# A change to a kernel

A Trainium2 kernel in Tile. Each change is traced through the code before it is run; then its result is given, and at the end why.

## The inputs

From the reference program:

~~~python
D_MODEL = 1024
BATCH = 1
SEQ = 256
DEPTH = 2
CHUNK = 64
Q_BLOCK = 128
MEM_LEN = 256
GMLP_BLOCK = 128
A_GROUPS = 4
A_CH = 128
A_WIDTH = A_GROUPS * A_CH
B_HEADS = 4
B_HEAD_DIM = 128
B_WIDTH = B_HEADS * B_HEAD_DIM
C_HEADS = 4
C_QK_DIM = 64
C_V_DIM = 2 * C_QK_DIM
C_WIDTH = C_HEADS * C_V_DIM
D_GROUPS = 8
D_WIDTH = 512
CONV_W = 3
EVEN_IN = 2 * A_WIDTH + 3 * B_WIDTH + B_HEADS
ODD_IN = 2 * (2 * C_HEADS * C_QK_DIM) + C_WIDTH + 3 * D_WIDTH
EVEN_MIX = A_WIDTH + B_WIDTH
ODD_MIX = C_WIDTH + D_WIDTH
M_HEADS = 4
M_HEAD_DIM = D_MODEL // M_HEADS
D_FF = 2816
N_EXPERTS = 8
TOP_K = 2
D_FF_EXPERT = 3584
REL_BUCKETS = 32
REL_MAX_DIST = 128
EPS = 1e-6
N_EVEN = (DEPTH + 1) // 2
N_ODD = DEPTH // 2
kernel_name = 'hybrid_streaming_encoder_gmlp_fox_diffattn_shortconv_moe'
~~~

The reference program's inputs, by name, type and shape:

~~~text
x: float32 [1, 256, 1024]
mem: float32 [1, 256, 1024]
norm_mix: float32 [2, 1024]
norm_mem_q: float32 [2, 1024]
norm_mem_kv: float32 [2, 1024]
norm_ffn: float32 [2, 1024]
norm_final: float32 [1024]
even_w_in: float32 [1, 1024, 2564]
fox_b_f: float32 [1, 4]
gmlp_v_gain: float32 [1, 512]
gmlp_w_s: float32 [1, 4, 128, 128]
gmlp_b_s: float32 [1, 4, 128]
even_w_out: float32 [1, 1024, 1024]
odd_w_in: float32 [1, 1024, 3072]
diff_lambda_q1: float32 [1, 64]
diff_lambda_k1: float32 [1, 64]
diff_lambda_q2: float32 [1, 64]
diff_lambda_k2: float32 [1, 64]
diff_subln_gain: float32 [1, 512]
conv_w: float32 [1, 3, 512]
odd_w_out: float32 [1, 1024, 1024]
rel_bias: float32 [32, 4]
mem_w_q: float32 [2, 1024, 1024]
mem_w_kv: float32 [2, 1024, 2048]
mem_w_o: float32 [2, 1024, 1024]
ffn_w_gate: float32 [1, 1024, 2816]
ffn_w_up: float32 [1, 1024, 2816]
ffn_w_down: float32 [1, 2816, 1024]
router_w: float32 [1, 1024, 8]
moe_w_gate: float32 [1, 8, 1024, 3584]
moe_w_up: float32 [1, 8, 1024, 3584]
moe_w_down: float32 [1, 8, 3584, 1024]
~~~

## The kernel

This version passes the check below. Parts that the changes do not touch are left out, as marked.

~~~python
import math
from contextlib import ExitStack
import numpy as np
import concourse.bass as bass
import concourse.tile as tile
from concourse import mybir
from concourse.masks import make_identity
from concourse._compat import with_exitstack
F32 = mybir.dt.float32
F32R = mybir.dt.float32r
I32 = mybir.dt.int32
AF = mybir.ActivationFunctionType
OP = mybir.AluOpType
AX = mybir.AxisListType
PSUM = bass.MemoryType.PSUM
DRAM = bass.MemoryType.DRAM
P = 128
D = 1024
KT = D // P
S = 256
EPS = 1e-6
NEG = -1.0e30
H = 4
# ... lines 24 to 33 stand in the diff
    m = np.zeros((32, 512), np.float32)
    for i in range(512):
        rel = i - 255
        n = abs(rel)
        if n < 8:
            b = n
        else:
            b = 7 + sum(n >= t for t in (8, 12, 16, 23, 32, 46, 64, 91))
# ... lines 42 to 48 stand in the diff
    rawp = ctx.enter_context(tc.tile_pool(name="raw", bufs=2))
    wp = ctx.enter_context(tc.tile_pool(name="wsplit", bufs=3))
    catp = ctx.enter_context(tc.tile_pool(name="cat", bufs=1))
    dp = ctx.enter_context(tc.tile_pool(name="dram", bufs=1, space=DRAM))
    psum = ctx.enter_context(ExitStack())
    mmp = psum.enter_context(tc.tile_pool(name="mm", bufs=2, space=PSUM))
    trp = psum.enter_context(tc.tile_pool(name="tr", bufs=2, space=PSUM))
    accp = psum.enter_context(tc.tile_pool(name="acc", bufs=4, space=PSUM))
    x = [xp.tile([P, D], F32, tag=f"x{t}", name=f"x{t}") for t in range(2)]
    ident = cp.tile([P, P], F32, tag="ident", name="ident")
    make_identity(nc, ident)
    mhalf = cp.tile([P, 4], F32, tag="mhalf", name="mhalf")
    nc.gpsimd.memset(mhalf, -0.5)
    def bcast(ap1d_tensor, offset, dims):
        return bass.AP(tensor=ap1d_tensor.tensor, offset=ap1d_tensor.offset + offset, ap=[[0, P]] + dims)
    pools = {"raw": [(rawp, "raw")], "w": [wp], "split": WSPLIT}
    cnt = {"raw": 0, "w": 0}
    gate = []
    chain = {}
    def behind(*names):
        st = ExitStack()
        for nm in names:
            st.enter_context(tc.issue_after(chain[nm].ins))
        return st
    def pick(kind):
        lst = pools[kind]
# ... lines 75 to 77 left out
    def load_raw(src, a, b, parts=1):
        p, tag = pick("raw")
        r = p.tile([P, a, b], F32, tag=tag, name="raw")
        m = a // parts
        for i in range(parts):
            with behind(*gate):
                chain["dma"] = nc.sync.dma_start(r[:, i * m:(i + 1) * m, :], src[:, i * m:(i + 1) * m, :])
            gate.clear()
        return r
    def load_w(src, a, b, parts=1):
        r = load_raw(src, a, b, parts)
        p = pick("w")
        wh = p.tile([P, a, b], F32R, tag="wh", name="wh")
        wl = p.tile([P, a, b], F32R, tag="wl", name="wl")
        rf, hf, lf = (v.rearrange("p a b -> p (a b)") for v in (r, wh, wl))
        n = a * b // parts
        for part in range(parts):
            for i, c0, c1 in pools["split"]:
                sl = slice(part * n + c0 * n // 8, part * n + c1 * n // 8)
                if i == 0:
                    chain["wh"] = nc.scalar.activation(hf[:, sl], rf[:, sl], AF.Copy)
                elif i == 1:
                    chain["wl"] = nc.vector.tensor_sub(lf[:, sl], rf[:, sl], hf[:, sl].bitcast(F32))
                else:
                    nc.gpsimd.tensor_sub(lf[:, sl], rf[:, sl], hf[:, sl].bitcast(F32))
        return wh, wl
    def split_to(hi, lo, src):
        return (nc.scalar.activation(hi, src, AF.Copy),
                nc.vector.tensor_sub(lo, src, hi.bitcast(F32)))
    def mm3(jobs, w_left, first, last, bank=False):
        with ExitStack() as st:
            for i, (ps, ah, al, bh, bl) in enumerate(jobs):
                f = first and (i == 0 if bank else all(j[0] is not ps for j in jobs[:i]))
                mm = nc.tensor.matmul(ps, ah, bh, start=f, stop=False, skip_group_check=bank)
                if bank and i == 0:
                    st.enter_context(tc.issue_after(mm.ins))
                nc.tensor.matmul(ps, *((ah, bl) if w_left else (al, bh)), start=False, stop=False, skip_group_check=bank)
            for i, (ps, ah, al, bh, bl) in enumerate(jobs):
                e = last and all(j[0] is not ps for j in jobs[i + 1:])
                mm = nc.tensor.matmul(ps, *((al, bh) if w_left else (ah, bl)), start=False, stop=e, skip_group_check=bank)
        return mm
    def rstd_of(ss, n, w=1, out=None, eps=EPS):
        ms = sm.tile([P, w], F32, tag="ms", name="ms")
        nc.vector.tensor_scalar(ms, ss, 1.0 / n, eps, op0=OP.mult, op1=OP.add)
        rs = sm.tile([P, w], F32, tag="rs", name="rs") if out is None else out
        chain["Pool"] = nc.gpsimd.tensor_tensor(rs, ms, mhalf[:, :w], op=OP.pow)
        return rs
    def norm_rows(xt, g, dst):
        ss = sm.tile([P, 2], F32, tag="ss", name="ss")
        lo, hi = slice(0, D // 2), slice(D // 2, D)
# ... lines 128 to 130 left out
        rs = rstd_of(ss[:, 1:2], D, eps=ss[:, 0:1])
# ... lines 132 to 134 left out
    def out_proj(cat, w, order, hook=None):
        ch, cl = cat
        acc = [[accp.tile([P, 512], F32, tag="acc", name="acc") for _ in range(2)] for _ in range(2)]
        def step(i, t, w2):
            wh, wl = w2
# ... lines 140 to 145 left out
        for i in range(2):
            w2 = piece(i)
            for t in range(2):
                step(i, t, w2)
        last = [piece(2), piece(3)]
# ... lines 151 to 156 left out
    def add_resid(acc, tiles=(0, 1)):
        for t in tiles:
            for n in range(2):
                sl = x[t][:, n * 512:(n + 1) * 512]
                chain["resid"] = nc.vector.tensor_tensor(sl, sl, acc[t][n], op=OP.add)
    def cat_tiles():
        return (catp.tile([P, KT, S], F32R, tag="ch", name="ch"),
                catp.tile([P, KT, S], F32R, tag="cl", name="cl"))
# ... lines 165 to 170 left out
    def route_consts():
        wr = cp.tile([P, KT, NE], F32, tag="wr", name="wr")
        nc.gpsimd.dma_start(wr, io["router_w"][0].rearrange("(k p) n -> p k n", p=P))
        gc = cp.tile([P, KT], F32, tag="gc", name="gc")
        gcr = t4([KT, P], "gcr")
        nc.gpsimd.dma_start(gcr, io["norm_ffn"][1].rearrange("(k p) -> k p", p=P))
        gcp = trp.tile([P, KT], F32, tag="tr", name="gcp")
        nc.tensor.transpose(gcp, gcr, ident[0:KT, 0:KT])
        nc.vector.tensor_copy(gc, gcp)
        nc.vector.tensor_tensor(wr, wr, gc[:, :, None].to_broadcast([P, KT, NE]), op=OP.mult)
        tri = cp.tile([P, NE, NE], F32, tag="tri", name="tri")
        nc.gpsimd.memset(tri, 1.0)
        nc.gpsimd.affine_select(tri, tri, pattern=[[1, NE], [-1, NE]], compare_op=OP.is_gt, fill=0.0,
                                base=0, channel_multiplier=0)
        ustr = cp.tile([P, P], F32, tag="ustr", name="ustr")
        nc.gpsimd.memset(ustr, 1.0)
        nc.gpsimd.affine_select(ustr, ustr, pattern=[[1, P]], compare_op=OP.is_gt, fill=0.0,
                                base=0, channel_multiplier=-1)
        ones = cp.tile([P, P], F32, tag="ones", name="ones")
# ... lines 190 to 196 stand in the diff
        sm = pre.enter_context(tc.tile_pool(name="small", bufs=4))
        ec = pre.enter_context(tc.tile_pool(name="preconst", bufs=1))
        s4 = pre.enter_context(tc.tile_pool(name="s4", bufs=6))
        s6 = pre.enter_context(tc.tile_pool(name="s6", bufs=3))
        def bank(shape, name="mm"):
            return trp.tile(shape, F32, tag="tr", name=name)
        def t4(shape, name, dt=F32):
            return s4.tile(shape, dt, tag="s4", name=name)
        def load_gain(vec):
            g = pA.tile([P, D], F32, tag="gain", name="gain")
            nc.sync.dma_start(g, bcast(vec, 0, [[1, D]]))
            return g
        def transpose_into(xs, t, dh, dl, wide=False):
            for gidx in range(2):
# ... lines 211 to 214 left out
                for k in range(4):
                    kk = gidx * 4 + k
                    nc.tensor.transpose(ps[:, k, :], xs[:, kk * P:(kk + 1) * P], ident)
                sl = (slice(None), slice(gidx * 4, gidx * 4 + 4), slice(t * P, (t + 1) * P))
                split_to(dh[sl], dl[sl], ps)
        def xnorm_T(vec, src, kind, g0=None, wide=False):
            g = load_gain(vec) if g0 is None else g0
            dh = pA.tile([P, KT, S], F32R, tag=kind + "h", name=kind + "h")
            dl = pA.tile([P, KT, S], F32R, tag=kind + "l", name=kind + "l")
            for t in range(2):
                xs = ps2.tile([P, D], F32, tag="xs", name="xs")
                if kind == "m":
                    nc.sync.dma_start(xs, src[0, t * P:(t + 1) * P, :])
# ... lines 228 to 231 left out
                    rs = rstd_of(ss, D)
# ... lines 233 to 238 left out
        def proj_ws(act, w, ncols, c0, into=None):
            ah, al = act
            wh, wl = load_w(w[:, c0:c0 + 256].rearrange("(k p) n -> p k n", p=P), KT, 256)
            ps = mmp.tile([P, 2, S], F32, tag="mm", name="pws") if into is None else into
# ... lines 243 to 247 left out
        def proj_ts(act, w, c0):
            ah, al = act
            pss = [accp.tile([P, 512], F32, tag="acc", name="pts") for _ in range(2)]
            for half in range(2):
                wh, wl = load_w(w[half * 512:(half + 1) * 512, c0:c0 + 512].rearrange("(k p) n -> p k n", p=P), 4, 512)
# ... lines 253 to 267 left out
        def mem_norm(l):
            mem_kv["T"] = xnorm_T(io["norm_mem_kv"][l], io["mem"], "m", wide=l == 0)
            mem_kv["K"] = pA.tile([P, KT, S], F32, tag="K", name="K")
# ... lines 271 to 284 left out
        def mem_attend(l, xT, filler):
            K, V = mem_kv["K"], mem_kv["V"]
# ... lines 287 to 316 left out
            def transposed(h):
                tp = bank([P, 2, S], "mtp")
# ... lines 319 to 331 left out
                o = mmp.tile([P, 2, S], F32, tag="mm", name="mo")
# ... lines 333 to 345 left out
        row = pA.tile([1, D], F32, tag="gain", name="row")
# ... lines 347 to 349 left out
        first = [accp.tile([P, 512], F32, tag="acc", name="gp") for _ in range(2)]
# ... lines 351 to 355 left out
        with behind("Pool"):
# ... lines 357 to 366 left out
            nc.gpsimd.affine_select(sel, sel, pattern=[[-1, H], [0, P]], compare_op=OP.is_equal, fill=0.0,
                                    base=0, channel_multiplier=1)
# ... lines 369 to 372 left out
            nc.gpsimd.affine_select(cmask[:, P:S], cmask[:, P:S], pattern=[[-1, P]], compare_op=OP.is_ge, fill=NEG,
                                    base=0, channel_multiplier=1)
        def probs_T(L, h, name):
            tp = bank([P, 3, P], name)
# ... lines 377 to 381 left out
        def even_mixer(xT):
# ... lines 383 to 443 left out
            for h in range(H):
# ... lines 445 to 447 left out
                o = mmp.tile([P, S], F32, tag="mm", name="eo")
                hs = slice(h * P, (h + 1) * P)
# ... lines 450 to 461 left out
            for t in range(2):
# ... lines 463 to 467 left out
                rs = rstd_of(ss, 128, H)
# ... lines 469 to 488 left out
        def ffn(xT):
            xh, xl = xT
            hh, hl = cat_tiles()
            acc = [[accp.tile([P, 512], F32, tag="acc", name="acc") for _ in range(2)] for _ in range(2)]
            nch = DFF // 256
            def gate_up(c):
                gp = proj_ws(xT, io["ffn_w_gate"][0], 256, c * 256)
                up = proj_ws(xT, io["ffn_w_up"][0], 256, c * 256, bank([P, 2, S], "pwu"))
                sg = t4([P, 2, S], "fsg")
# ... lines 498 to 501 left out
            def down(c):
                wh, wl = load_w(io["ffn_w_down"][0][c * 256:(c + 1) * 256, :].rearrange("(k p) n -> p k n", p=P), 2, D)
# ... lines 504 to 557 left out
        def odd_mixer(xT, bias):
# ... lines 559 to 601 left out
            for h in range(H):
# ... lines 603 to 605 left out
                hs = slice(h * P, (h + 1) * P)
# ... lines 607 to 609 left out
            for t in range(2):
# ... lines 611 to 614 left out
                rs = rstd_of(ss, 128, H)
# ... lines 616 to 619 left out
                tp = bank([P, H, P], "ont")
# ... lines 621 to 623 left out
            for i in range(2):
                hT = t4([P, 2, S], "chT")
# ... lines 626 to 631 left out
                for f in range(2):
# ... lines 633 to 636 left out
                    nc.vector.scalar_tensor_tensor(c[:, f, 2:S], y[:, f, 0:S - 2], cw[:, 0, m:m + 1], c[:, f, 2:S],
                                                   op0=OP.mult, op1=OP.add)
                ps = proj_ws(xT, w, 256, 2048 + i * 256)
                nc.vector.tensor_tensor(c, c, ps, op=OP.mult)
                split_to(cat[0][:, 4 + 2 * i:6 + 2 * i, :], cat[1][:, 4 + 2 * i:6 + 2 * i, :], c)
            return out_proj(cat, io["odd_w_out"][0], (0, 1, 2, 3))
# ... lines 643 to 645 left out
        xT = xnorm_T(io["norm_mem_q"][0], x, "n")
# ... lines 647 to 653 left out
        add_resid(out_proj(cat, io["mem_w_o"][0], (0, 1, 2, 3)))
        if done(1):
            return
        xT = xnorm_T(io["norm_ffn"][0], x, "n")
        for i in range(2):
            mem_k_piece(1, i)
        bias = odd_consts()
        add_resid(ffn(xT))
        if done(2):
            return
        xT = xnorm_T(io["norm_mix"][1], x, "n")
        for i in range(2, 4):
            mem_k_piece(1, i)
        add_resid(odd_mixer(xT, bias))
        if done(3):
# ... lines 669 to 675 stand in the diff
        mA = moe.enter_context(tc.tile_pool(name="macts", bufs=1))
# ... lines 677 to 683 stand in the diff
        comb = mA.tile([P, 2, NE + 1], F32, tag="comb", name="comb")
        msk = mA.tile([P, 2, NE], F32, tag="msk", name="msk")
# ... lines 686 to 691 stand in the diff
        nc.gpsimd.dma_start(g, bcast(io["norm_ffn"][1], 0, [[1, D]]))
        se_first = m2.tile([P, 2, P], F32, tag="sg", name="se", bufs=1)
        first_gather = []
        def route(t, acc):
            add_resid(acc, (t,))
            ht = rht[:, t, :, :]
            for gidx in range(2):
                tp = mbank([P, 4, P], "rtp")
                for k in range(4):
                    kk = gidx * 4 + k
                    nc.tensor.transpose(tp[:, k, :], x[t][:, kk * P:(kk + 1) * P], ident)
                chain["ht"] = nc.scalar.activation(ht[:, gidx * 4:gidx * 4 + 4, :], tp, AF.Copy)
            lp = mmp.tile([P, NE], F32, tag="mm", name="rlp")
            for kk in range(KT):
                chain["lp"] = nc.tensor.matmul(lp, ht[:, kk, :], wr[:, kk, :], start=kk == 0, stop=kk == KT - 1)
            for n in range(2):
                sl = slice(n * 512, (n + 1) * 512)
                nc.gpsimd.tensor_tensor(hN[t][:, sl], x[t][:, sl], g[:, sl], op=OP.mult)
            ss = sm.tile([P, 2], F32, tag="ss", name="ss")
            junk = mA.tile([P, 512], F32, tag="y", name="junk")
            with behind("ht"):
                for n in range(2):
                    chain["ACT"] = nc.scalar.activation(junk, x[t][:, n * 512:(n + 1) * 512], AF.Square,
                                                        accum_out=ss[:, n:n + 1])
            nc.vector.tensor_tensor(ss[:, 0:1], ss[:, 0:1], ss[:, 1:2], op=OP.add)
            rstd_of(ss[:, 0:1], D, out=comb[:, t, NE:NE + 1])
            c1 = sm.tile([P, NE, NE], F32, tag="c1", name="c1", bufs=1)
            c2 = sm.tile([P, NE, NE], F32, tag="c2", name="c2", bufs=1)
            lg = lgs[:, t, :]
            nc.vector.tensor_copy(lg, lp)
            other = lg[:, None, :].to_broadcast([P, NE, NE])
            own = lg[:, :, None].to_broadcast([P, NE, NE])
            nc.vector.tensor_tensor(c2, other, own, op=OP.is_equal)
            nc.vector.tensor_tensor(c1, other, own, op=OP.is_gt)
            nc.vector.tensor_tensor(c2, c2, tri, op=OP.mult)
            nc.vector.tensor_tensor(c1, c1, c2, op=OP.add)
            nc.vector.tensor_reduce(rank[:, t, :], c1, axis=AX.X, op=OP.add)
            nc.vector.tensor_scalar(msk[:, t, :], rank[:, t, :], 1.5, None, op0=OP.is_lt)
            def gather(t, i):
                for k in range(4):
                    kk = i * 4 + k
                    nc.tensor.matmul(first_gather[i][:, k, :], hN[t][:, kk * P:(kk + 1) * P], se_first[:, t, :],
# ... lines 734 to 736 left out
                with behind("lp"):
                    gather(0, 0)
            pp = mmp.tile([P, NE], F32, tag="mm", name="pp")
            if t:
                nc.tensor.matmul(pp, ones, msk[:, 0, :], start=True, stop=False)
            chain["pp"] = nc.tensor.matmul(pp, ustr, msk[:, t, :], start=t == 0, stop=True)
            off = sm.tile([P, NE], F32, tag="off", name="off")
            nc.vector.tensor_scalar(off, msk[:, t, :], -1000.0, 1000.0, op0=OP.mult, op1=OP.add)
            nc.vector.tensor_tensor(pos[:, t, :], pp, off, op=OP.add)
            slots(se_first[:, t, :], t, 0)
            if t:
                with behind("pp"):
# ... lines 749 to 754 stand in the diff
                s0 = sm.tile([P, NE], F32, tag="s0", name="s0")
                s1 = sm.tile([P, NE], F32, tag="s1", name="s1")
                nc.vector.tensor_scalar(s0, rank[:, t, :], 0.0, None, op0=OP.is_equal)
                nc.vector.tensor_scalar(s1, rank[:, t, :], 1.0, None, op0=OP.is_equal)
                v0 = sm.tile([P, 2], F32, tag="v0", name="v0")
                tmp = sm.tile([P, 2, NE], F32, tag="rtmp", name="rtmp")
                nc.vector.tensor_tensor(tmp[:, 0, :], s0, lg, op=OP.mult)
                nc.vector.tensor_tensor(tmp[:, 1, :], s1, lg, op=OP.mult)
                nc.vector.tensor_reduce(v0, tmp, axis=AX.X, op=OP.add)
                ge = sm.tile([P, 2], F32, tag="ge", name="ge")
                nc.vector.tensor_tensor(ge[:, 0:1], v0[:, 1:2], v0[:, 0:1], op=OP.subtract)
                nc.scalar.activation(ge[:, 1:2], ge[:, 0:1], AF.Exp, scale=comb[:, t, NE:NE + 1])
                nc.vector.tensor_scalar(ge[:, 0:1], ge[:, 1:2], 1.0, None, op0=OP.add)
# ... lines 768 to 782 stand in the diff
            n = min(2, NE - e)
            se = m2.tile([P, 2, 2, P], F32R, tag="sg", name="sp", bufs=1)
            for t in range(2):
                for i in range(2):
                    slots(se[:, t, i, :], t, min(e + i, NE - 1))
            for q in range(4):
                if q < 2:
                    ps = mbank([P, 2, 2, P], "xg")
                else:
                    ps = accp.tile([P, 2, 2, P], F32, tag="acc", name="xg")
                for k in range(2):
                    kk = 2 * q + k
                    sl = slice(kk * P, (kk + 1) * P)
# ... lines 796 to 802 stand in the diff
            se = m2.tile([P, 2, P], F32, tag="sg", name="so", bufs=1)
            for t in range(2):
                slots(se[:, t, :], t, e)
            return se
        def slot_rstd(e):
            se = one_hot(e)
            tp = mbank([P, 1], "rsp")
            for t in range(2):
                nc.tensor.matmul(tp, se[:, t, :], comb[:, t, NE:NE + 1], start=t == 0, stop=t == 1)
            rs = m2.tile([P, 1], F32, tag="rs", name="rs")
            nc.vector.tensor_copy(rs, tp)
            return rs
        def slots_T(e):
            se = one_hot(e)
            tp = mbank([P, 2, P], "setp")
            for t in range(2):
                nc.tensor.transpose(tp[:, t, :], se[:, t, :], ident)
            st = m2.tile([P, 2, P], F32R, tag="st", name="st", bufs=1)
# ... lines 821 to 828 stand in the diff
            ready = list(ready)
            for w in (wg, wu):
                if res and between is not None:
                    with behind("PE"):
                        between()
# ... lines 834 to 853 stand in the diff
            hs = pool.tile([P, 2, 4, P], F32R, tag=tag, name="hs")
            hh, hl = hs[:, 0, :, :], hs[:, 1, :, :]
            chain["hh"], chain["hl"] = split_to(hh, hl, tp)
# ... lines 857 to 862 stand in the diff
        def split_y(yacc, n, pool=mA, tag="y"):
            y = pool.tile([P, 2, 512], F32R, tag=tag, name="y")
            split_to(y[:, 0, :], y[:, 1, :], yacc[n])
            return y
        def scatter(e, st, y, n):
            sl = slice(n * 512, (n + 1) * 512)
            for t in range(2):
                ps = mbank([P, 512], "sc")
                for i in range(2):
                    nc.tensor.matmul(ps, st[:, t, :], y[:, i, :], start=i == 0, stop=i == 1)
                nc.vector.scalar_tensor_tensor(x[t][:, sl], ps, comb[:, t, e:e + 1], x[t][:, sl],
                                               op0=OP.mult, op1=OP.add)
        acc = out_proj(cat, io["mem_w_o"][1], (0, 1, 2, 3), hook=route if stop is None else None)
        if stop is not None:
            add_resid(acc)
        if done(4):
            return
# ... lines 880 to 886 stand in the diff
        w_first = [gate_piece(wg, 0, 0, 0)]
        with behind("ACT", "DVE", "Pool"):
            w_first.append(gate_piece(wg, 0, 0, 1))
        pools["split"] = ((0, 0, 4), (0, 4, 8), (2, 0, 2), (2, 2, 4), (2, 4, 6), (2, 6, 8))
        with behind("wh"):
            w_first.append(gate_piece(wu, 0, 0, 0))
        pools["split"] = WSPLIT_MOE
        with behind("wh", "wl"):
            for i in range(2):
                hi, lo = (a[:, 1, i * 4:i * 4 + 4, :] for a in xg_all)
                chain["ACT"] = nc.scalar.activation(hi, first_gather[i], AF.Copy)
                chain["DVE"] = nc.vector.tensor_sub(lo, first_gather[i], hi.bitcast(F32))
        xh = [ps2.tile([P, D], F32R, tag="xs", name=f"xh{t}") for t in range(2)]
        def final_gain():
            p, tag = pick("raw")
            row = p.tile([1, D], F32, tag=tag, name="gfrow")
            nc.sync.dma_start(row, io["norm_final"].rearrange("(a n) -> a n", a=1))
            p, tag = pick("raw")
            gf = p.tile([P, D], F32, tag=tag, name="gf")
            for n in range(2):
                ps = accp.tile([P, 512], F32, tag="acc", name="gfp")
# ... lines 908 to 913 stand in the diff
                if e == NE - 1 and c == nch - 1:
                    gf = final_gain()
                def between():
                    nonlocal y, st, nrs
                    if c == 1 and e:
                        scatter(e - 1, st, y, 0)
                        y = split_y(pyacc, 1)
                    elif c == 4:
                        st = slots_T(e)
                    elif c == nch - 1 and e + 1 < NE:
                        nrs = slot_rstd(e + 1)
                if e == 0 and c == 0:
                    with behind("ACT", "DVE"):
                        gu = gate_up(e, c, xg, w_first)
                        rs = slot_rstd(0)
                else:
                    gu = gate_up(e, c, xg, between=between)
# ... lines 931 to 936 stand in the diff
                                split_to(xh[t], xl[:, t, :], x[t])
                if c == nch - 1 and e % 2 == 0 and e + 1 < NE:
# ... lines 939 to 945 stand in the diff
                    if c == 1 and e:
                        scatter(e - 1, st, y, 1)
                    if pc == nch - 1:
                        pyacc = nacc
# ... lines 950 to 965 stand in the diff
            lo, hi = slice(0, 512), slice(512, D)
            before(0)
            for t in range(2):
                nc.scalar.activation(yo[t][:, 1, lo], x[t][:, lo], AF.Square, accum_out=ss[t][:, 0:1])
                nc.gpsimd.tensor_tensor(yo[t][:, 0, lo], x[t][:, lo], gf[:, lo], op=OP.mult)
                nc.vector.tensor_scalar(ss[t][:, 0:1], ss[t][:, 0:1], 1.0 / D, EPS, op0=OP.mult, op1=OP.add)
            before(1)
            rs = []
            for t in range(2):
                nc.scalar.activation(yo[t][:, 1, hi], x[t][:, hi], AF.Square, accum_out=ss[t][:, 1:2])
                rs.append(rstd_of(ss[t][:, 1:2], D, eps=ss[t][:, 0:1]))
            for t in range(2):
                nc.scalar.activation(yo[t][:, 0, lo], yo[t][:, 0, lo], AF.Copy, scale=rs[t])
                nc.vector.scalar_tensor_tensor(yo[t][:, 0, hi], x[t][:, hi], rs[t], gf[:, hi], op0=OP.mult, op1=OP.mult)
                nc.sync.dma_start(out[0, t * P:(t + 1) * P, :], yo[t][:, 0, :])
        pe, pc, (hh, hl), yacc = prev
        with behind("hh", "hl"):
            w2 = down_w(pe, pc, 2)
        down(pc, (hh, hl), yacc, w2)
# ... lines 985 to 1001 stand in the diff
                    for t in range(2):
                        nc.vector.tensor_scalar(sr[:, t, :], se[:, t, :], comb[:, t, NE:NE + 1], None, op0=OP.mult)
                    xgo = catp.tile([P, KT, P], F32, tag="ch", name="xg_o")
                    for gidx in range(2):
                        ps = mbank([P, 4, P], "xg_ps")
                        for k in range(4):
                            kk = gidx * 4 + k
                            for t in range(2):
                                for i, xx in enumerate((xh[t], xl[:, t, :])):
                                    nc.tensor.matmul(ps[:, k, :], xx[:, kk * P:(kk + 1) * P].bitcast(F32), sr[:, t, :],
                                                     start=t == i == 0, stop=t == i == 1)
                            nc.vector.tensor_scalar(xgo[:, kk, :], ps[:, k, :], gc[:, kk:kk + 1], None, op0=OP.mult)
                    tp = mbank([P, 3, P], "st_ps")
                    for t in range(2):
                        nc.tensor.transpose(tp[:, t, :], se[:, t, :], ident)
                    for t in range(2):
                        nc.tensor.matmul(tp[:, 2, 0:1], se[:, t, :], comb[:, t, e:e + 1], start=t == 0, stop=t == 1)
                    st = m2.tile([P, 2, P], F32, tag="st", name="st_o", bufs=1)
                    nc.vector.tensor_copy(st, tp[:, 0:2, :])
                    gs = m2.tile([P, 1], F32, tag="rs", name="gs_o")
                    nc.vector.tensor_copy(gs, tp[:, 2, 0:1])
                    yo = [mmp.tile([P, 512], F32, tag="mm", name=f"yo{n}") for n in range(2)]
                    for c in range(nch):
# ... lines 1025 to 1031 stand in the diff
                                    nc.tensor.matmul(ps[:, f, :], raws[kk // 4][:, kk % 4, f * P:(f + 1) * P],
                                                     xgo[:, kk, :], start=kk == 0, stop=kk == KT - 1)
                            sgs.append(ps)
                        ho = m2.tile([P, 4, P], F32, tag="sg", name="ho", bufs=1)
                        nc.scalar.activation(ho, sgs[0], AF.Silu)
# ... lines 1037 to 1043 stand in the diff
                                    nc.tensor.matmul(yo[n], ho[:, kk, :], rw[:, k, n * 512:(n + 1) * 512],
                                                     start=c == 0 and kk == 0, stop=c == nch - 1 and kk == 3)
                    y = catp.tile([P, D], F32, tag="cl", name="y_o")
                    for n in range(2):
                        sl = slice(n * 512, (n + 1) * 512)
                        nc.vector.tensor_scalar(y[:, sl], yo[n], gs, None, op0=OP.mult)
                    for t in range(2):
                        for n in range(2):
                            sl = slice(n * 512, (n + 1) * 512)
                            ps = mbank([P, 512], "sc_o")
                            nc.tensor.matmul(ps, st[:, t, :], y[:, sl], start=True, stop=True)
                            nc.vector.tensor_tensor(x[t][:, sl], x[t][:, sl], ps, op=OP.add)
            finish(final_gain(), lambda n: None)
# ... lines 1057 to 1061 left out
def kernel(**inputs):
# ... lines 1063 to 1065 left out
    arrays, io = {}, {}
    for name in _INS:
        a = np.ascontiguousarray(inputs[name])
        arrays[f"in_{name}_dram"] = a
        io[name] = nc.dram_tensor(f"in_{name}_dram", a.shape, mybir.dt.from_np(a.dtype), kind="ExternalInput").ap()
    oh = rel_onehot()
    arrays["in_onehot_dram"] = oh
    io["onehot"] = nc.dram_tensor("in_onehot_dram", oh.shape, F32, kind="ExternalInput").ap()
    out = nc.dram_tensor("out_0_dram", (1, S, D), F32, kind="ExternalOutput").ap()
# ... lines 1075 to 1078 left out
~~~

## The check

Each version is built for the chip and then run in the instruction-level simulator with its race detector on. The run must end, and the outputs must be finite and agree with the reference within bounds. A version can fail by a data race, a semaphore race, a deadlock, NaN or inf, wrong values, a read of memory that it has not written, or a refusal by the build. The simulator fills memory that was never written with NaN and refuses most reads of bytes that still belong to an earlier tile. Tile gives a tile its slot at its first write; tiles of one tag take their slots in the order in which the code first writes them, while other ready work may be reordered; a deadlock over slots is found when the kernel is built.

## Change 1, to the kernel above

~~~diff
--- before.py
+++ after.py
@@ -24,10 +24,12 @@
 DFF = 2816
 DFFE = 3584
 NE = 8
-RAW2 = 3
+RAW2 = 4
 WSPLIT = ((0, 0, 4), (1, 0, 4), (0, 4, 8), (1, 4, 8))
 WSPLIT_MOE = ((0, 0, 4), (0, 4, 8), (1, 0, 8))
 CAP = 128
+SCAP = 64
+SMALL = (2, 4, 6)
 LAM_INIT = 0.8 - 0.6 * math.exp(-0.3)
 GELU_C = 2.0 * math.sqrt(2.0 / math.pi)
 def rel_onehot():
@@ -42,7 +44,7 @@
         m[b + (16 if rel > 0 else 0), i] = 1.0
     return m
 @with_exitstack
-def trunk_kernel(ctx: ExitStack, tc: tile.TileContext, io, out, stop=None, cap=CAP):
+def trunk_kernel(ctx: ExitStack, tc: tile.TileContext, io, out, stop=None):
     nc = tc.nc
     cp = ctx.enter_context(tc.tile_pool(name="const", bufs=1))
     xp = ctx.enter_context(tc.tile_pool(name="resid", bufs=1))
@@ -190,7 +192,13 @@
         nc.gpsimd.memset(ones, 1.0)
         iota = cp.tile([P, P], F32, tag="iota", name="iota")
         nc.gpsimd.iota(iota, pattern=[[1, P]], base=0, channel_multiplier=0, allow_small_or_imprecise_dtypes=True)
-        return wr, gc, tri, ustr, ones, iota
+        iota2 = cp.tile([P, 2, SCAP], F32, tag="iota2", name="iota2")
+        nc.gpsimd.iota(iota2, pattern=[[0, 2], [1, SCAP]], base=0, channel_multiplier=0,
+                       allow_small_or_imprecise_dtypes=True)
+        place = cp.tile([P, 4, 2], F32, tag="place", name="place")
+        nc.gpsimd.iota(place, pattern=[[1, 4], [4, 2]], base=0, channel_multiplier=0,
+                       allow_small_or_imprecise_dtypes=True)
+        return wr, gc, tri, ustr, ones, iota, iota2.rearrange("p a b -> p (a b)"), place.rearrange("p a b -> p (a b)")
     pA = ctx.enter_context(tc.tile_pool(name="acts", bufs=1))
     ps2 = ctx.enter_context(tc.tile_pool(name="xs", bufs=2))
     with ExitStack() as pre:
@@ -669,7 +677,7 @@
             return
         xT = xnorm_T(io["norm_mem_q"][1], x, "n")
         with behind("resid", "Pool"):
-            wr, gc, tri, ustr, ones, iota = route_consts()
+            wr, gc, tri, ustr, ones, iota, iota2, place = route_consts()
         mem_v_half(1, 0)
         cat = mem_attend(1, xT, lambda: mem_v_half(1, 1))
     with ExitStack() as moe:
@@ -677,7 +685,6 @@
         sm = moe.enter_context(tc.tile_pool(name="msmall", bufs=2))
         m2 = moe.enter_context(tc.tile_pool(name="macts2", bufs=2))
         raw2 = moe.enter_context(tc.tile_pool(name="raw2", bufs=RAW2))
-        wp2 = moe.enter_context(tc.tile_pool(name="wsplit2", bufs=1))
         def mbank(shape, name="mm"):
             return trp.tile(shape, F32, tag="tr", name=name)
         xl = mA.tile([P, 2, D], F32R, tag="xl", name="xl")
@@ -686,6 +693,10 @@
         pos = mA.tile([P, 2, NE], F32, tag="pos", name="pos")
         lgs = mA.tile([P, 2, NE], F32, tag="lgs", name="lgs")
         rank = mA.tile([P, 2, NE], F32, tag="rank", name="rank")
+        byp = mA.tile([P, 4, NE], F32, tag="byp", name="byp")
+        pm = mA.tile([P, NE, NE], F32, tag="pm", name="pm")
+        cint = mA.tile([1, NE + 1], I32, tag="cint", name="cint")
+        ids = [0] + [None] * (NE - 1)
         rht = pA.tile([P, 2, KT, P], F32, tag="V", name="rht")
         hN = [ps2.tile([P, D], F32, tag="xs", name=f"h{t}") for t in range(2)]
         g = pA.tile([P, D], F32, tag="gain", name="g")
@@ -749,6 +760,33 @@
                     gather(0, 1)
                 for i in range(2):
                     gather(1, i)
+        def places():
+            cc = mbank([P, NE], "cc")
+            for t in range(2):
+                nc.tensor.matmul(cc, ones, msk[:, t, :], start=t == 0, stop=t == 1)
+            key = sm.tile([P, NE], F32, tag="s0", name="key")
+            nc.vector.scalar_tensor_tensor(key, cc, float(NE), iota[:, 0:NE], op0=OP.mult, op1=OP.add)
+            nc.vector.memset(key[:, 0:1], -1.0)
+            c1 = sm.tile([P, NE, NE], F32, tag="c1", name="c1", bufs=1)
+            nc.vector.tensor_tensor(c1, key[:, None, :].to_broadcast([P, NE, NE]),
+                                    key[:, :, None].to_broadcast([P, NE, NE]), op=OP.is_lt)
+            rk = sm.tile([P, NE], F32, tag="s1", name="rk")
+            nc.vector.tensor_reduce(rk, c1, axis=AX.X, op=OP.add)
+            nc.vector.tensor_tensor(pm, rk[:, None, :].to_broadcast([P, NE, NE]),
+                                    place[:, :, None].to_broadcast([P, NE, NE]), op=OP.is_equal)
+            for i, src in enumerate((pos[:, 0, :], pos[:, 1, :], iota[:, 0:NE], cc)):
+                c2 = sm.tile([P, NE, NE], F32, tag="c2", name="c2", bufs=1)
+                nc.vector.tensor_tensor(c2, pm, src[:, None, :].to_broadcast([P, NE, NE]), op=OP.mult)
+                nc.vector.tensor_reduce(byp[:, i, :], c2, axis=AX.X, op=OP.add)
+            over = sm.tile([P, 2], F32, tag="v0", name="over")
+            nc.vector.tensor_reduce(over[:, 0:1], byp[:, 3, :], axis=AX.X, op=OP.max)
+            nc.vector.tensor_scalar(over[:, 1:2], byp[:, 3, SMALL[-1]:SMALL[-1] + 1], float(CAP - SCAP), None, op0=OP.add)
+            nc.vector.tensor_tensor(over[:, 0:1], over[:, 0:1], over[:, 1:2], op=OP.max)
+            nc.vector.tensor_copy(cint[:, 0:NE], byp[0:1, 2, :])
+            nc.vector.tensor_copy(cint[:, NE:NE + 1], over[0:1, 0:1])
+            for p in range(1, NE):
+                ids[p] = nc.values_load(cint[0:1, p:p + 1], engines=[mybir.EngineType.SP], min_val=0, max_val=NE - 1,
+                                        skip_runtime_bounds_check_because="an expert's number lies in 0..7")
         def gates():
             for t in range(2):
                 lg = lgs[:, t, :]
@@ -768,15 +806,24 @@
                 nc.vector.reciprocal(ge[:, 0:1], ge[:, 0:1])
                 nc.vector.tensor_tensor(ge[:, 1:2], ge[:, 1:2], ge[:, 0:1], op=OP.mult)
                 nc.vector.tensor_scalar(comb[:, t, 0:NE], s0, ge[:, 0:1], None, op0=OP.mult)
-                nc.vector.scalar_tensor_tensor(comb[:, t, 0:NE], s1, ge[:, 1:2], comb[:, t, 0:NE], op0=OP.mult, op1=OP.add)
+                nc.vector.scalar_tensor_tensor(s0, s1, ge[:, 1:2], comb[:, t, 0:NE], op0=OP.mult, op1=OP.add)
+                c2 = sm.tile([P, NE, NE], F32, tag="c2", name="c2", bufs=1)
+                nc.vector.tensor_tensor(c2, pm, s0[:, None, :].to_broadcast([P, NE, NE]), op=OP.mult)
+                nc.vector.tensor_reduce(comb[:, t, 0:NE], c2, axis=AX.X, op=OP.add)
         def slots(dst, t, e):
-            chain["DVE"] = nc.vector.tensor_scalar(dst, iota, pos[:, t, e:e + 1], None, op0=OP.is_equal)
-            if cap < P:
-                nc.vector.memset(dst.bitcast(F32)[..., cap:P], 0.0)
-        def gained(kk, dst, src):
-            dh, dl = (xg_all[i][:, dst, kk, :] for i in range(2))
-            chain["ACT"] = nc.scalar.activation(dh, src, AF.Copy, scale=gc[:, kk:kk + 1])
-            chain["DVE"] = nc.vector.scalar_tensor_tensor(dl, src, gc[:, kk:kk + 1], dh.bitcast(F32), op0=OP.mult, op1=OP.subtract)
+            at = byp[:, t, e:e + 1] if ids[1] is not None else pos[:, t, e:e + 1]
+            chain["DVE"] = nc.vector.tensor_scalar(dst, iota2 if e in SMALL else iota, at, None, op0=OP.is_equal)
+        def gained(kk, e, n, src):
+            dh, dl = (xg_all[i][:, 0:n, kk, :] for i in range(2))
+            g1 = gc[:, kk:kk + 1]
+            chain["ACT"] = nc.scalar.activation(dh, src, AF.Copy, scale=g1)
+            for i in range(n):
+                if e + i in SMALL:
+                    dst = hi = dh[:, i, SCAP:P]
+                    rows = src[:, i, SCAP:P]
+                else:
+                    dst, hi, rows = dl[:, i, :], dh[:, i, :], src[:, i, :]
+                chain["DVE"] = nc.vector.scalar_tensor_tensor(dst, rows, g1, hi.bitcast(F32), op0=OP.mult, op1=OP.subtract)
         def xg_of(i):
             return [a[:, i, :, :] for a in xg_all]
         def gather_pair(e):
@@ -796,7 +843,7 @@
                     for t in range(2):
                         nc.tensor.matmul(ps[:, k, :, :], xh[t][:, sl], se[:, t, :, :], start=t == 0, stop=False)
                         nc.tensor.matmul(ps[:, k, :, :], xl[:, t, sl], se[:, t, :, :], start=False, stop=t == 1)
-                    gained(kk, slice(0, n), ps[:, k, 0:n, :])
+                    gained(kk, e, n, ps[:, k, 0:n, :])
         wg, wu, wd = io["moe_w_gate"][0], io["moe_w_up"][0], io["moe_w_down"][0]
         nch = DFFE // 512
         def one_hot(e):
@@ -821,8 +868,15 @@
             nc.scalar.activation(st, tp, AF.Copy)
             return st
         def gate_piece(w, e, c, half):
-            return load_w(w[e, half * 512:(half + 1) * 512, c * 512:(c + 1) * 512]
+            return load_w(w[ids[e], half * 512:(half + 1) * 512, c * 512:(c + 1) * 512]
                           .rearrange("(k p) n -> p k n", p=P), 4, 512)
+        def mm2(jobs, first, last):
+            for which in range(2):
+                for i, (ps, a, *b) in enumerate(jobs):
+                    f = first and which == 0 and all(j[0] is not ps for j in jobs[:i])
+                    e = last and which == 1 and all(j[0] is not ps for j in jobs[i + 1:])
+                    mm = nc.tensor.matmul(ps, a, b[which], start=f, stop=e)
+            return mm
         def gate_up(e, c, xg, ready=(), between=None):
             xgh, xgl = xg
             res = []
@@ -834,20 +888,40 @@
                 ps = accp.tile([P, 512], F32, tag="acc", name="gu")
                 for half in range(2):
                     wh, wl = ready.pop(0) if ready else gate_piece(w, e, c, half)
-                    mm = mm3([(ps, xgh[:, half * 4 + k, :], xgl[:, half * 4 + k, :], wh[:, k, :], wl[:, k, :])
-                         for k in range(4)], False, half == 0, half == 1)
+                    if e in SMALL:
+                        mm = mm2([(ps, xgh[:, half * 4 + k, :], wh[:, k, :], wl[:, k, :]) for k in range(4)],
+                                 half == 0, half == 1)
+                    else:
+                        mm = mm3([(ps, xgh[:, half * 4 + k, :], xgl[:, half * 4 + k, :], wh[:, k, :], wl[:, k, :])
+                                  for k in range(4)], False, half == 0, half == 1)
                 res.append(ps)
                 chain["PE"] = mm
             return res
-        def gated(res, rs):
+        def gated(e, res, rs):
+            if e in SMALL:
+                sg = m2.tile([P, 2, 512], F32, tag="sgs", name="sgs", bufs=1)
+                for i in range(2):
+                    nc.scalar.activation(sg[:, i, :], res[i], AF.Copy, scale=rs)
+                return sg
             sg = m2.tile([P, 512], F32, tag="sg", name="sg", bufs=1)
             nc.scalar.activation(sg, res[0], AF.Silu, scale=rs)
             nc.vector.scalar_tensor_tensor(sg, res[1], rs, sg, op0=OP.mult, op1=OP.mult)
             return sg
         def down_w(e, c, parts=1):
-            return [load_w(wd[e, c * 512 + half * 256:c * 512 + half * 256 + 256, :]
+            return [load_w(wd[ids[e], c * 512 + half * 256:c * 512 + half * 256 + 256, :]
                            .rearrange("(k p) n -> p k n", p=P), 2, D, parts) for half in range(2)]
-        def to_hT(sg, pool=pA, tag="gain"):
+        def to_hT(e, sg, pool=pA, tag="gain"):
+            if e in SMALL:
+                tp = mbank([P, 2, 4, SCAP], "htp")
+                for i in range(2):
+                    for k in range(4):
+                        nc.tensor.matmul(tp[:, i, k, :], sg[:, i, k * P:(k + 1) * P], twice, start=True, stop=True)
+                h = m2.tile([P, 4, SCAP], F32, tag="hsm", name="hsm", bufs=1)
+                nc.scalar.activation(h, tp[:, 0, :, :], AF.Silu)
+                nc.vector.tensor_tensor(h, h, tp[:, 1, :, :], op=OP.mult)
+                hs = pool.tile([P, 4, P], F32R, tag=tag, name="hs")
+                chain["hh"], chain["hl"] = split_to(hs[:, :, 0:SCAP], hs[:, :, SCAP:P], h)
+                return hs, None
             tp = mbank([P, 4, P], "htp")
             for k in range(4):
                 nc.tensor.transpose(tp[:, k, :], sg[:, k * P:(k + 1) * P], ident)
@@ -857,6 +931,10 @@
             return hh, hl
         def down(c, hT, yacc, w2, ns=(0, 1)):
             hh, hl = hT
+            if hl is None:
+                return mm2([(yacc[n], hh[:, half * 2 + k, :], w2[half][0][:, k, n * 512:(n + 1) * 512],
+                             w2[half][1][:, k, n * 512:(n + 1) * 512])
+                            for half in range(2) for n in ns for k in range(2)], c == 0, c == nch - 1)
             return mm3([(yacc[n], hh[:, half * 2 + k, :], hl[:, half * 2 + k, :],
                   w2[half][0][:, k, n * 512:(n + 1) * 512], w2[half][1][:, k, n * 512:(n + 1) * 512])
                  for half in range(2) for n in ns for k in range(2)], False, c == 0, c == nch - 1)
@@ -880,7 +958,6 @@
         pools["raw"] = ([(rawp, "raw")] + [(pA, tag) for tag in ("mh", "ml", "nh", "nl", "K")]
                         + [(raw2, "raw")] * RAW2 + [(pA, "V"), (rawp, "raw")])
         cnt["raw"] = cnt["w"] = 0
-        pools["w"] = [wp] * 3 + [wp2]
         pools["split"] = WSPLIT_MOE
         xg_all = [catp.tile([P, 2, KT, P], F32R, tag=tg, name=tg) for tg in ("ch", "cl")]
         xg = xg_of(1)
@@ -908,6 +985,9 @@
                 nc.tensor.matmul(ps, ones[0:1, :], row[:, n * 512:(n + 1) * 512], start=True, stop=True)
                 nc.scalar.activation(gf[:, n * 512:(n + 1) * 512], ps, AF.Copy)
             return gf
+        twice = mA.tile([P, SCAP], F32, tag="twice", name="twice")
+        for i in range(2):
+            nc.gpsimd.tensor_copy(twice[i * SCAP:(i + 1) * SCAP, :], ident[i * SCAP:(i + 1) * SCAP, i * SCAP:(i + 1) * SCAP])
         prev = y = st = nrs = pyacc = gf = None
         for e in range(NE):
             for c in range(nch):
@@ -931,6 +1011,7 @@
                 if e == 0 and c in (1, 2):
                     with behind("wh", "wl"):
                         if c == 1:
+                            places()
                             gates()
                         else:
                             for t in range(2):
@@ -939,7 +1020,7 @@
                     gather_pair(e + 1)
                 if prev is not None:
                     w2 = down_w(*prev[:2])
-                sg = gated(gu, rs)
+                sg = gated(e, gu, rs)
                 if prev is not None:
                     pe, pc, phT, nacc = prev
                     down(pc, phT, nacc, w2)
@@ -950,16 +1031,9 @@
                         y = split_y(pyacc, 0)
                 if c == 0:
                     yacc = [mmp.tile([P, 512], F32, tag="mm", name=f"y{n}") for n in range(2)]
-                hT = to_hT(sg) if e + 1 < NE or c + 1 < nch else to_hT(sg, mA, "y")
+                hT = to_hT(e, sg) if e + 1 < NE or c + 1 < nch else to_hT(e, sg, mA, "y")
                 prev = (e, c, hT, yacc)
             xg, rs = xg_of(e % 2), nrs
-        cc = mbank([P, NE], "cc")
-        for t in range(2):
-            nc.tensor.matmul(cc, ones, msk[:, t, :], start=t == 0, stop=t == 1)
-        cmax = sm.tile([P, 1], F32, tag="cmax", name="cmax")
-        nc.vector.tensor_reduce(cmax, cc, axis=AX.X, op=OP.max)
-        cint = mA.tile([1, 1], I32, tag="cint", name="cint")
-        nc.vector.tensor_copy(cint, cmax[0:1, :])
         def finish(gf, before):
             yo = [pA.tile([P, 2, D], F32, tag=("ml", "V")[t], name="yo") for t in range(2)]
             ss = [sm.tile([P, 2], F32, tag="ss", name="ss") for _ in range(2)]
@@ -985,17 +1059,17 @@
         def last_scatter(n):
             scatter(pe, st, split_y(yacc, n, pA, ("gain", "K")[n]), n)
         finish(gf, last_scatter)
-        cv = nc.values_load(cint[0:1, 0:1], min_val=0, max_val=S,
+        cv = nc.values_load(cint[0:1, NE:NE + 1], min_val=0, max_val=S + CAP - SCAP,
                             skip_runtime_bounds_check_because="a count of 256 tokens lies in 0..256")
-        with tc.If(cv > cap):
+        with tc.If(cv > CAP):
             for e in range(NE):
-                for r0 in range(cap, S, P):
+                for r0 in range(SCAP if e in SMALL else CAP, S, P):
                     se = mA.tile([P, 2, P], F32, tag="y", name="se_o")
                     ws = min(P, S - r0)
                     if ws < P:
                         nc.vector.memset(se, 0.0)
                     po = sm.tile([P, 2], F32, tag="po", name="po")
-                    nc.vector.tensor_scalar(po, pos[:, :, e], float(-r0), None, op0=OP.add)
+                    nc.vector.tensor_scalar(po, byp[:, 0:2, e], float(-r0), None, op0=OP.add)
                     for t in range(2):
                         nc.vector.tensor_scalar(se[:, t, 0:ws], iota[:, 0:ws], po[:, t:t + 1], None, op0=OP.is_equal)
                     sr = m2.tile([P, 2, P], F32, tag="sg", name="sr_o", bufs=1)
@@ -1025,7 +1099,7 @@
                         sgs = []
                         for w in (wg, wu):
                             ps = accp.tile([P, 4, P], F32, tag="acc", name="gu_o")
-                            raws = [load_raw(w[e, half * 512:(half + 1) * 512, c * 512:(c + 1) * 512]
+                            raws = [load_raw(w[ids[e], half * 512:(half + 1) * 512, c * 512:(c + 1) * 512]
                                              .rearrange("(k p) n -> p k n", p=P), 4, 512) for half in range(2)]
                             for f in range(4):
                                 for kk in range(KT):
@@ -1037,7 +1111,7 @@
                         nc.vector.tensor_tensor(ho, ho, sgs[1], op=OP.mult)
                         for half in range(2):
                             rr = c * 512 + half * 256
-                            rw = load_raw(wd[e, rr:rr + 256, :].rearrange("(k p) n -> p k n", p=P), 2, D)
+                            rw = load_raw(wd[ids[e], rr:rr + 256, :].rearrange("(k p) n -> p k n", p=P), 2, D)
                             for k in range(2):
                                 kk = half * 2 + k
                                 for n in range(2):
~~~

### Trace

1. The diff by hunk.
- `RAW2` 3 to 4; `SCAP`, `SMALL` added; the `cap` argument dropped.
- `iota2` and `place` added to the const pool. `wp2` removed. `byp`, `pm`, `cint`, `ids` added.
- `places()`: tag `tr`, small tags `s0`, `s1`, `c1`, `c2`, `v0`; seven SP register loads.
- `gates` permutes `comb`; `slots`, `gained`, `gate_up`, `gated`, `to_hT`, `down` gain small-expert forms (tags `sgs`, `hsm`), `mm2` is added, and `gate_piece` and `down_w` index the weights by `ids[e]`.
- `pools["w"]` falls to `[wp]`; `pools["raw"]` grows with `RAW2`.
- `twice` added; the count block moves into `places`; the overflow block uses `byp`, `ids`, `SCAP`.

2. Does `place` give the intended order? Pattern `[[1, 4], [4, 2]]` flattens to 0,4,1,5,2,6,3,7. Expert 0 has key -1, hence rank 0 and position 0. Positions 2, 4, 6 take ranks 1, 2, 3, the three smallest of the others. `byp[:, 3, 6]` is then the largest small count; adding 64 and testing against 128 is the test count > 64. The maximum is 256 + 64 = 320, equal to `max_val=S + CAP - SCAP`.

3. Operands of `places`: `cc` is [P, 8] in PSUM, and each vector op that reads it has its other input in SBUF, so one PSUM tensor per instruction. `cint` is written at partition 0 from partition 0 before `values_load`. Before `places`, `slots` is called with e = 0 only and takes `pos[:, t, 0]`, the same data as position 0. `comb[:, t, 0:NE]` is read into `s0` before the reduce overwrites it.

4. Small-expert arithmetic. `iota2` repeats 0..63, so slots j and 64+j gather the same token. ACT writes hi into 128 columns, then DVE writes `src*g1 - hi` over columns 64..127 of `dh`; the in-place operand has the identical pattern. `mm2` multiplies [hi|lo] by wh and wl, giving rows hi·w and lo·w. In `to_hT`, `twice` (two stacked 64×64 identities) adds row j and row 64+j. `tp` is 2·4·64 = 512 fp32, one 2 KiB bank. Each matmul there is a complete group, so a cleared bit loses no sum. `st` has both halves one-hot, so `scatter` adds the two halves of y. `slot_rstd` fills both halves as well.

5. `mm2` flags: in `down`, jobs run yacc[0], yacc[0], yacc[1], yacc[1], and again for half 1. `start` falls on the first job of each bank with `which == 0`, and `stop` on the last with `which == 1`. The two accumulators are separate banks. For e = 2 the last chunk is handled at e = 3, c = 0, and `hl is None` picks the right form from the tuple in `prev`.

6. Is three-deep `wp` too few? `w_first` holds three pieces. The fourth, `gate_piece(wu, 0, 0, 1)`, needs the slot of `wg` half 0, which the first eight-odd matmuls free before it is consumed. Afterwards at most the two `down_w` pieces are live together. No cycle here.

7. Space in the MoE phase: `wp2` gave 2·8 KiB = 16384 bytes. Additions are raw 8192, `sgs` 4096, `hsm` 1024, `twice` 256, `iota2` 512, `byp` 128, `pm` 256 and some tens of bytes, about 14.5 KiB. The phase shrinks. The earlier phase grows by about half a KiB; its total cannot be formed.

8. Does the longer raw ring move a long-lived tile? New list: 0 rawp, 1 mh, 2 ml, 3 nh, 4 nl, 5 K, 6..9 raw2, 10 V, 11 rawp; length 12. Old list: 6..8 raw2, 9 V, 10 rawp; length 11. `final_gain` takes two entries through `pick("raw")` and keeps `gf` until `finish`.

9. Picks since `cnt["raw"] = cnt["w"] = 0`: at the top of e = 7, c = 6, 55 chunks are complete. Gate and up pieces: 55·4 = 220, with `w_first` supplying three of the first four. `down_w` ran in every iteration but the first: 54·2 = 108. Total 328. `places` and `gates` pick nothing. `final_gain` comes before that iteration's `gate_up`.

10. Old: 328 mod 11 = 9, so `row` took V and `gf` took rawp. V is freed after the row's matmuls, and `yo[1]` can use it. New: 328 mod 12 = 4, so `row` takes nl and `gf` takes index 5, `(pA, "K")`. The body of `pick` is left out; this assumes it indexes with the count and then increments, which its three lines fit but do not show.

11. Who else writes tag K at the end? `last_scatter(n)` calls `split_y(yacc, n, pA, ("gain", "K")[n])`, so n = 1 writes a new tile of tag K, and `pA` has `bufs=1`. That write needs `gf` released. `gf` is last read by `scalar_tensor_tensor(yo[t][:, 0, hi], x[t][:, hi], rs[t], gf[:, hi], ...)`, which follows `before(1)` and reads `x[t][:, hi]`, updated by `scatter(pe, st, y, 1)`. That scatter needs the y tile in K. So y waits for `gf`, `gf` waits for its reader, the reader waits for x, and x waits for y. No other slot exists in the tag.

12. Could reordering break the cycle? Every link is a data dependence or the slot's release, so no order of ready work helps. The remaining eight raw picks after `gf` take indices 6..11, 0, 1, which never touch K or ml, and the one at index 10, in V, is freed by its split before `yo[1]` needs the tag, so they add no further conflict.

13. Remaining places. `twice` is written over all 128 partitions before its first matmul at e = 2. In the overflow block r0 = 64 covers 64..191 and r0 = 192 covers 64 more with `se` cleared. SP reads `ids` only after its loads; indexing an AP with a loaded value is a builder matter that the lines do not settle.

14. Weighing: arithmetic, banks and weight slots hold. The slot cycle on tag K is certain on every schedule if `pick` counts in the usual way, and is met while the kernel is built. The forecast is a deadlock over the K slot between `gf` and the final y tile.

Verdict before the run: it deadlocks (chance of passing: 17 in 100).

### Result

The version deadlocked.

~~~text
DeadlockException: Deadlock detected!
Tile y_13545 (needed by I-13546, InstActivation from kernel.py::107) is waiting for a slot of tag 'K' of pool 'acts' (bufs=1); all of that tag's slots are held by gf_13344.
If the tiles on a line above must be live at the same time, raise bufs= for their tag or give some of them another tag.
  line 1149, in kernel: with tile.TileContext(nc) as tc:
~~~

## Trying a fix

Steps 8 to 12 found this fault. In the message, `gf_13344` is the gain from step 10's index 5, and `y_13545` is `last_scatter(1)`'s tile, whose first writer is I-13546; both need the single slot (bufs=1) of tag K in pool `acts`. Moving that last tile to `nh` breaks the cycle.

~~~diff
--- before.py
+++ after.py
@@ -1058,5 +1058,5 @@
         down(pc, (hh, hl), yacc, w2)
         def last_scatter(n):
-            scatter(pe, st, split_y(yacc, n, pA, ("gain", "K")[n]), n)
+            scatter(pe, st, split_y(yacc, n, pA, ("gain", "nh")[n]), n)
         finish(gf, last_scatter)
         cv = nc.values_load(cint[0:1, NE:NE + 1], min_val=0, max_val=S + CAP - SCAP,
~~~

Tag `nh` is index 3; its last raw piece before `finish` precedes pick 328 and is freed by its split. The eight later picks before `finish` and both `yo` tiles avoid `nh`, and its existing 8 KiB slot holds the 4 KiB y. If the 11 overflow blocks make 462 picks from 338, their `row` and `gf` take indices 8 and 9, in `raw2`. Races or value errors hidden by the build failure remain the risk. Chance of passing: 77 in 100.

The patched version passed the check.

The pass confirms that the K-slot cycle is gone and that no second fault shows in the check; the patched version was not run on a chip. The patch cures the fault by giving the last y tile another borrowed tag, adds no wait around `gf`, and gives up no part of the change. The forecast's account of `nh`, and its overflow count, 338 plus 462 giving indices 8 and 9, rest on the left-out body of `pick`; the pass does not prove the indices.

## Why change 1 failed

The rule is that a tile needs a free slot at its first write, and a slot is freed only after the last use of the tile that holds it. Its first half comes from the stated check. Before the change the ring of 11 entries protected these lines: 328 mod 11 = 9, so the row took `V` and the gain took `rawp`, which left the named tag free.

On a chip. The build stops while the instructions are being ordered, so no program exists and nothing reaches a chip.

The trace in hindsight. The forecast was right, by the real cause: steps 9 to 11 decided it, and 328, 4 and index 5 recount correctly.

Step 2, "The maximum is 256 + 64 = 320", is false as a maximum, though safe as a bound. The two experts of each of 256 tokens make 512 in all, and four experts have counts at least as large as that of position 6. That count is therefore at most 102, its sum with 64 at most 166, and the tested value at most 256.

Step 6, "the first eight-odd matmuls free", is false for the whole piece: `mm3` on four jobs issues twelve matmuls. `wh` is free after eight, but `wl` only after the last four.

Step 7, "about 14.5 KiB", is false: the listed sizes give 14464 bytes, and with tens of bytes more about 14.2 KiB, still under 16384.

Step 12, "The remaining eight raw picks after `gf`", counts only those before `finish`: the overflow block's `load_raw` calls and its own `final_gain()` pick from the same ring later, K and ml included. They follow `finish` in the code, so the cycle stands.

Step 10 rested on the left-out body of `pick`; the holder that the message names settles that doubt for this pick. The loaded expert index left open in step 13 is settled for the build and simulator by the patched version, which keeps it.

To carry over. When a change alters the length of a rotating list of borrowed tags, or the number of picks made from it, recount which tag each long-lived tile picked from it receives. Then check that no later tile that needs the same slot, because its tag has no other one free, must be written before the long-lived tile's last use.
